# A change to a kernel

A Trainium2 kernel in Tile. Each change is traced through the code before it is run; then its result is given, and at the end why.

## The inputs

From the reference program:

~~~python
D_MODEL = 1024
BATCH = 1
SEQ = 1024
DEPTH = 2
N_MIXERS = 2
N_HEADS = 8
QK_HEAD_DIM = 128
V_HEAD_DIM = 128
KV_RANK = 256
IDX_HEADS = 8
IDX_HEAD_DIM = 64
TOPK_MAX = 256
Q_BLOCK = 128
A_IN = N_HEADS * QK_HEAD_DIM + KV_RANK + IDX_HEADS * IDX_HEAD_DIM + IDX_HEAD_DIM + IDX_HEADS
GMLP_HALF = 2 * D_MODEL
GMLP_GROUPS = 8
GMLP_GROUP_DIM = GMLP_HALF // GMLP_GROUPS
CHUNK = 128
D_FF = -(-8 * D_MODEL // (3 * 256)) * 256
N_MOD = 6
EPS = 1e-6
N_A = (DEPTH + 1) // 2
N_B = DEPTH // 2
kernel_name = 'hybrid_dsa_gmlp_swiglu_adaln'
_drawn_inputs = setup_inputs
def setup_inputs(seed: int = 0) -> dict:
    key = jax.random.key(seed)
    ks = jax.random.split(key, 24)
    f32 = jnp.float32
    nrm = lambda k, shape, s: jax.random.normal(k, shape, f32) * s
    D = D_MODEL
    return {
        'x': nrm(ks[0], (BATCH, SEQ, D), 1.0),
        'c': nrm(ks[1], (BATCH, D), 1.0),
        'mod_w': nrm(ks[2], (DEPTH, D, N_MOD * D), 0.5 * D ** -0.5),
        'mod_b': nrm(ks[3], (DEPTH, N_MOD * D), 0.02),
        'norm_mix_g': 1.0 + nrm(ks[4], (DEPTH, D), 0.02),
        'norm_ffn_g': 1.0 + nrm(ks[5], (DEPTH, D), 0.02),
        'a_w_in': nrm(ks[6], (N_A, D, A_IN), D ** -0.5),
        'a_g_kv': 1.0 + nrm(ks[7], (N_A, KV_RANK), 0.02),
        'a_g_kidx': 1.0 + nrm(ks[8], (N_A, IDX_HEAD_DIM), 0.02),
        'a_b_kidx': nrm(ks[9], (N_A, IDX_HEAD_DIM), 0.02),
        'a_w_uk': nrm(ks[10], (N_A, N_HEADS, QK_HEAD_DIM, KV_RANK), QK_HEAD_DIM ** -0.5),
        'a_w_uv': nrm(ks[11], (N_A, N_HEADS, KV_RANK, V_HEAD_DIM), KV_RANK ** -0.5),
        'a_w_o': nrm(ks[12], (N_A, N_HEADS * V_HEAD_DIM, D), (N_HEADS * V_HEAD_DIM) ** -0.5),
        'b_w_in': nrm(ks[13], (N_B, D, 2 * GMLP_HALF), D ** -0.5),
        'b_ln_g': 1.0 + nrm(ks[14], (N_B, GMLP_HALF), 0.02),
        'b_ln_b': nrm(ks[15], (N_B, GMLP_HALF), 0.02),
        'b_w_s': nrm(ks[16], (N_B, GMLP_GROUPS, CHUNK, CHUNK), 0.5 * CHUNK ** -0.5),
        'b_b_s': 1.0 + nrm(ks[17], (N_B, GMLP_GROUPS, CHUNK), 0.1),
        'b_w_out': nrm(ks[18], (N_B, GMLP_HALF, D), GMLP_HALF ** -0.5),
        'ffn_w_gate': nrm(ks[19], (DEPTH, D, D_FF), D ** -0.5),
        'ffn_w_up': nrm(ks[20], (DEPTH, D, D_FF), D ** -0.5),
        'ffn_w_down': nrm(ks[21], (DEPTH, D_FF, D), D_FF ** -0.5),
        'final_g': 1.0 + nrm(ks[22], (D,), 0.02),
    }
def setup_inputs(seed=0):
    import zlib
    import numpy as np
    out = dict(_drawn_inputs(seed))
    spreads = {}
    factors = {'norm_mix_g': 6.774,
     'norm_ffn_g': 6.822,
     'a_g_kv': 8.0,
     'a_g_kidx': 8.0,
     'a_b_kidx': 8.0,
     'b_ln_g': 47.854,
     'b_ln_b': 47.556,
     'final_g': 8.227,
     'b_b_s': 3.395}
    for name, (base, spread) in spreads.items():
        noise = np.random.default_rng([zlib.crc32(name.encode()), seed]).standard_normal(out[name].shape)
        drawn = base * np.exp(spread * noise) if base else spread * noise
        out[name] = __import__('jax').numpy.asarray(drawn.astype(out[name].dtype))
    for name, factor in factors.items():
        out[name] = (out[name] * factor).astype(out[name].dtype)
    return out
~~~

## The kernel

This version passes the check below.

~~~python
from contextlib import ExitStack
import concourse.bass as bass
import concourse.tile as tile
from concourse import mybir
from concourse.masks import make_identity
from concourse._compat import with_exitstack
F32 = mybir.dt.float32
F32R = mybir.dt.float32r
BF16 = mybir.dt.bfloat16
I32 = mybir.dt.int32
I16 = mybir.dt.int16
AF = mybir.ActivationFunctionType
ALU = mybir.AluOpType
PSUM = bass.MemoryType.PSUM
DRAM = bass.MemoryType.DRAM
P = 128
D = 1024
T = 1024
KT = 8
CW = 512
NH = 8
NB = 8
TOPK = 256
FT = 22
GE = 16
EPS = 1e-6
NEG = -3.0e38
ATT_SCALE = 128 ** -0.5
IDX_SCALE = (8 ** -0.5) * (64 ** -0.5)
VSTEP = (1, 2)
V_MODB, V_NMIX, V_NFFN, V_FIN, V_GKV, V_LNG, V_LNB, V_N = 0, 96, 112, 128, 136, 138, 154, 170
@with_exitstack
def trunk(ctx, tc, xT, c, modT, vec, kgb, w_idx, w_a, wuk, wuv, wo, wg, wu, wd,
          bwu, bwv, bwo, bws, bbs, outT):
    nc = tc.nc
    PE, DVE, ACT, POOL, SP = nc.tensor, nc.vector, nc.scalar, nc.gpsimd, nc.sync
    cst = ctx.enter_context(tc.tile_pool(name="cst", bufs=1))
    pg = ctx.enter_context(tc.tile_pool(name="pg", bufs=37))
    wrp = ctx.enter_context(tc.tile_pool(name="wrp", bufs=2))
    wsp = ctx.enter_context(tc.tile_pool(name="wsp", bufs=8))
    tmp = ctx.enter_context(tc.tile_pool(name="tmp", bufs=4))
    sm = ctx.enter_context(tc.tile_pool(name="sm", bufs=4))
    psa = ctx.enter_context(tc.tile_pool(name="psa", bufs=4, space=PSUM))
    psb = ctx.enter_context(tc.tile_pool(name="psb", bufs=4, space=PSUM))
    drm = ctx.enter_context(tc.tile_pool(name="drm", bufs=1, space=DRAM))
    def page(name, dt=F32):
        return pg.tile([P, 1024], dt, name=name, tag="pg")
    def t2(name, dt=F32):
        return tmp.tile([P, CW], dt, name=name, tag="t2")
    def pa(name):
        return psa.tile([P, CW], F32, name=name, tag="pa")
    def pb(name):
        return psb.tile([P, CW], F32, name=name, tag="pb")
    def hl(name):
        t = pg.tile([P, 2, CW], F32R, name=name, tag="pg")
        return t[:, 0, :], t[:, 1, :]
    def f(ap):
        return ap.bitcast(F32)
    def split_w(src, n, name, pool=None, eng=None, rpool=None):
        pl_, tag = pool or (wsp, "ws")
        rp, rtag = rpool or (wrp, "wr")
        r = rp.tile([P, 1024], F32, name=name + "r", tag=rtag)
        SP.dma_start(r[:, :n], src)
        h = pl_.tile([P, 1024], F32R, name=name + "h", tag=tag)
        l = pl_.tile([P, 1024], F32R, name=name + "l", tag=tag)
        ACT.copy(h[:, :n], r[:, :n])
        (eng or DVE).tensor_sub(l[:, :n], r[:, :n], f(h[:, :n]))
        return h, l
    def kslices(hl, n, w=P):
        h, l = hl
        return [(h[:, k * w:(k + 1) * w], l[:, k * w:(k + 1) * w]) for k in range(n)]
    def mm3(ps, st, mv, first, last):
        sh, sl = st
        mh, ml = mv
        PE.matmul(ps, sh, mh, start=first, stop=False)
        PE.matmul(ps, sh, ml, start=False, stop=False)
        PE.matmul(ps, sl, mh, start=False, stop=last)
    def acc_mm(ps, sts, mvs):
        n = len(sts)
        for i in range(n):
            mm3(ps, sts[i], mvs[i], i == 0, i == n - 1)
    def evac(ps, hi, lo):
        ACT.copy(hi, ps)
        DVE.tensor_sub(lo, ps, f(hi))
    ident = cst.tile([P, P], F32, name="ident")
    make_identity(nc, ident)
    ones = cst.tile([P, P], F32, name="ones")
    DVE.memset(ones, 1.0)
    V = cst.tile([P, V_N], F32, name="V")
    SP.dma_start(V, vec)
    cb = page("cb")
    SP.dma_start(cb, c.to_broadcast([P, D]))
    cact = page("cact")
    ACT.activation(cact, cb, AF.Silu)
    modv = [cst.tile([P, 48], F32, name=f"modv{l}") for l in range(2)]
    asc = [[cst.tile([P, KT], F32, name=f"asc{l}{s}") for s in range(2)] for l in range(2)]
    def mod_dot(l, j, m=None):
        if m is None:
            m = wrp.tile([P, 1024], F32, name="md", tag="wr")
        SP.dma_start(m, modT[l, j])
        dot = sm.tile([P, 1], F32, name="dot")
        DVE.scalar_tensor_tensor(m, m, 1.0, cact, op0=ALU.mult, op1=ALU.mult, accum_out=dot)
        DVE.tensor_add(modv[l][:, j:j + 1], dot, V[:, V_MODB + 48 * l + j:V_MODB + 48 * l + j + 1])
    def mod_a(l, s, k):
        gcol = (V_NFFN if s else V_NMIX) + 8 * l + k
        j = 24 * s + 8 + k
        DVE.scalar_tensor_tensor(asc[l][s][:, k:k + 1], modv[l][:, j:j + 1], 1.0, V[:, gcol:gcol + 1],
                                 op0=ALU.add, op1=ALU.mult)
    def rsqrt_small(v, n):
        s = sm.tile([P, 8], F32, name="rs_s")
        ACT.activation(s[:, :n], v, AF.Sqrt)
        y0 = sm.tile([P, 8], F32, name="rs_y0")
        DVE.reciprocal(y0[:, :n], s[:, :n])
        t = sm.tile([P, 8], F32, name="rs_t")
        DVE.tensor_mul(t[:, :n], y0[:, :n], y0[:, :n])
        DVE.scalar_tensor_tensor(t[:, :n], t[:, :n], -0.5, v, op0=ALU.mult, op1=ALU.mult)
        y = sm.tile([P, 8], F32, name="rs_y")
        DVE.scalar_tensor_tensor(y[:, :n], t[:, :n], 1.5, y0[:, :n], op0=ALU.add, op1=ALU.mult)
        return y
    def rstd_bcast(xs, n_feat, acc=None, sqs=None):
        st = pb("st")
        if acc is None:
            acc = tmp.tile([P, CW], F32, name="acc", tag="acc", bufs=1)
        for k, x in enumerate(xs):
            if k == 0:
                ACT.activation(acc, x, AF.Square)
            else:
                sq = sqs[k] if sqs else t2("sq")
                ACT.activation(sq, x, AF.Square)
                DVE.tensor_add(acc, acc, sq)
        v = sm.tile([P, 8], F32, name="var")
        for b in range(4):
            PE.matmul(st[:, b:b + 1], acc[:, b * P:(b + 1) * P], ones[:, 0:1], start=True, stop=True)
        DVE.tensor_scalar(v[:, :4], st[:, :4], 1.0 / n_feat, EPS, op0=ALU.mult, op1=ALU.add)
        y = rsqrt_small(v[:, :4], 4)
        dg = t2("dg")
        DVE.tensor_mul(dg.rearrange("p (b t) -> p b t", b=4), ident[:, None, :].to_broadcast([P, 4, P]),
                       y[:, :4, None].to_broadcast([P, 4, P]))
        rb = pb("rb")
        PE.matmul(rb, ones, dg, start=True, stop=True)
        return rb
    def norm_k(x, rb, a, sh, k):
        xr = t2("xr")
        DVE.tensor_mul(xr, x, rb)
        h = t2("hf")
        ACT.activation(h, xr, AF.Identity, scale=a[:, k:k + 1], bias=sh[:, k:k + 1])
        hi, lo = hl("h")
        ACT.copy(hi, h)
        (POOL if k % 2 else DVE).tensor_sub(lo, h, f(hi))
        return hi, lo
    def norm_chunk(xp, ch, a, sh):
        cs = slice(ch * CW, ch * CW + CW)
        rb = rstd_bcast([x[:, cs] for x in xp], D)
        return [norm_k(xp[k][:, cs], rb, a, sh, k) for k in range(KT)]
    x0 = [page("x0") for _ in range(KT)]
    for ch in range(2):
        for k in range(KT):
            SP.dma_start(x0[k][:, ch * CW:(ch + 1) * CW], xT[k, :, ch * CW:(ch + 1) * CW])
    rbs = page("rbs")
    acc0 = page("acc0")
    sq0 = [page("sq0") for _ in range(KT)]
    for ch in range(2):
        cs = slice(ch * CW, ch * CW + CW)
        ACT.copy(rbs[:, cs], rstd_bcast([x[:, cs] for x in x0], D, acc0[:, cs], [t[:, cs] for t in sq0]))
    def mod_first(k):
        mod_dot(0, 8 + k, page("md"))
        mod_dot(0, k, page("md"))
        mod_a(0, 0, k)
    mod_first(0)
    wis = kslices(split_w(w_idx, 8 * 72, "wi", pool=(pg, "pg"), rpool=(pg, "pg")), KT, 72)
    wqi = [kslices(split_w(w_a[10 + i], 1024, "wqi", eng=POOL, rpool=(pg, "pg")), KT) for i in range(4)]
    h0 = [[], []]
    kwp = [psa.tile([P, CW], F32, name="kw_ps", tag="pa") for _ in range(2)]
    qip = {(0, 0): pa("qi_ps"), (1, 0): pa("qi_ps")}
    for i in range(4):
        qip[i, 1] = pb("qi_ps")
    Q0 = 256
    def q_in(hlk, ch):
        return [t[:, Q0:] for t in hlk] if ch == 0 else hlk
    for k in range(KT):
        for ch in range(2):
            cs = slice(ch * CW, ch * CW + CW)
            h0[ch].append(norm_k(x0[k][:, cs], rbs[:, cs], asc[0][0], modv[0][:, 0:8], k))
        if k + 1 < KT:
            mod_first(k + 1)
        for ch in range(2):
            mm3(kwp[ch][:72], wis[k], h0[ch][k], k == 0, k == KT - 1)
        for (i, ch), p in qip.items():
            n = CW if ch else CW - Q0
            mm3(p[:, :n], wqi[i][k], q_in(h0[ch][k], ch), k == 0, k == KT - 1)
    kw = page("kw")
    for ch in range(2):
        DVE.tensor_copy(kw[:72, ch * CW:(ch + 1) * CW], kwp[ch][:72])
    qiA = [page("qiA", F32R) for _ in range(2)]
    qiB = [page("qiB", F32R) for _ in range(4)]
    def q_slot(h, ch):
        if ch == 0:
            return qiA[h // 4][:, (h % 4) * 256:(h % 4 + 1) * 256]
        return qiB[h // 2][:, (h % 2) * CW:(h % 2 + 1) * CW]
    def q_out(i, ch, p):
        n = CW if ch else CW - Q0
        q0, q1 = q_slot(2 * i, ch), q_slot(2 * i + 1, ch)
        ACT.copy(q0[0:64], p[0:64, :n])
        DVE.tensor_sub(q0[64:128], p[0:64, :n], f(q0[0:64]))
        ACT.copy(q1[64:128], p[64:128, :n])
        DVE.tensor_sub(q1[0:64], p[64:128, :n], f(q1[64:128]))
    for (i, ch), p in qip.items():
        q_out(i, ch, p)
    for i in range(2, 4):
        p = pa("qi_ps")
        acc_mm(p[:, :CW - Q0], wqi[i], [q_in(a, 0) for a in h0[0]])
        q_out(i, 0, p)
    wc = [kslices(split_w(w_a[8 + i], 1024, "wc", eng=POOL), KT) for i in range(2)]
    knat = page("knat")
    kn = knat[:, :NB * 72].rearrange("p (b d) -> p b d", b=NB)
    for ch in range(2):
        p = pb("kn_ps")
        for b in range(4):
            PE.transpose(p[:, b * 72:(b + 1) * 72], kw[:72, (ch * 4 + b) * P:(ch * 4 + b + 1) * P], ident[:72, :72])
        DVE.tensor_copy(knat[:, ch * 288:(ch + 1) * 288], p[:, :288])
    gb = cst.tile([P, 2, 64], F32, name="gb")
    SP.dma_start(gb, kgb.to_broadcast([P, 128]).rearrange("p (a d) -> p a d", a=2))
    mv = cst.tile([P, NB, 2], F32, name="mv")
    for b in range(NB):
        st6 = sm.tile([P, 6], F32, name="st6")
        DVE.bn_stats(st6, kn[:, b, 0:64])
        DVE.bn_aggr(mv[:, b, :], st6)
    kv_ = sm.tile([P, NB], F32, name="kvar")
    DVE.tensor_scalar(kv_, mv[:, :, 1], EPS, None, op0=ALU.add)
    kr = rsqrt_small(kv_, NB)
    kdup = page("kdup")
    kd = kdup.rearrange("p (b u d) -> p b u d", b=NB, u=2)
    for b in range(NB):
        DVE.tensor_scalar(kd[:, b, 0, :], kn[:, b, 0:64], mv[:, b, 0:1], kr[:, b:b + 1],
                          op0=ALU.subtract, op1=ALU.mult)
    DVE.tensor_mul(kd[:, :, 0, :], kd[:, :, 0, :], gb[:, 0:1, :].to_broadcast([P, NB, 64]))
    DVE.tensor_add(kd[:, :, 1, :], kd[:, :, 0, :], gb[:, 1:2, :].to_broadcast([P, NB, 64]))
    DVE.tensor_copy(kd[:, :, 0, :], kd[:, :, 1, :])
    aw = cst.tile([P, NB, 8], F32, name="aw")
    sg = cst.tile([P, NB, 8], F32, name="sg")
    DVE.tensor_scalar(sg, kn[:, :, 64:72], 0.0, 2.0, op0=ALU.is_ge, op1=ALU.mult)
    DVE.tensor_scalar(sg, sg, -1.0, None, op0=ALU.add)
    DVE.scalar_tensor_tensor(aw, kn[:, :, 64:72], IDX_SCALE, sg, op0=ALU.mult, op1=ALU.mult)
    kiH, kiL = page("kiH", F32R), page("kiL", F32R)
    for ch in range(2):
        p = pb("kT_ps")
        for b in range(4):
            PE.transpose(p[:, b * P:(b + 1) * P], kdup[:, (ch * 4 + b) * P:(ch * 4 + b + 1) * P], ident)
        evac(p, kiH[:, ch * CW:(ch + 1) * CW], kiL[:, ch * CW:(ch + 1) * CW])
    ckv = [(page("ch", F32R), page("cl", F32R)) for _ in range(2)]
    def ckv_chunk(ch):
        cs = slice(ch * CW, ch * CW + CW)
        craw = page("cr").rearrange("p (a t) -> p a t", a=2)
        for i in range(2):
            p = pb("c_ps")
            acc_mm(p, wc[i], h0[ch])
            ACT.copy(craw[:, i, :], p)
        rb = rstd_bcast([craw[:, i, :] for i in range(2)], 256)
        for i in range(2):
            cr = craw[:, i, :]
            DVE.scalar_tensor_tensor(cr, cr, V[:, V_GKV + i:V_GKV + i + 1], rb, op0=ALU.mult, op1=ALU.mult)
            ACT.copy(ckv[i][0][:, cs], cr)
            POOL.tensor_sub(ckv[i][1][:, cs], cr, f(ckv[i][0][:, cs]))
    ckv_chunk(0)
    blocks = list(range(2, NB))
    ng = len(blocks)
    groups = ((0, 1), (2, 3), (4, 5))
    sc, bias = {}, {}
    p24 = page("sc")
    sc[2], sc[4] = p24[:, :384], p24[:, 384:1024]
    for qb in (3, 5):
        sc[qb] = page("sc")[:, :(qb + 1) * P]
    for qb in (6, 7):
        sc[qb] = wsp.tile([P, 1024], F32, name="scw", tag="ws")[:, :(qb + 1) * P]
    for qbs in ((3, 2, 1, 0), (5, 4), (7, 6)):
        t = pg.tile([P, 2048], BF16, name="bias", tag="pg")
        o = 0
        for qb in qbs:
            bias[qb] = t[:, o:o + (qb + 1) * P]
            o += (qb + 1) * P
    for qb in range(2):
        n = (qb + 1) * P
        POOL.memset(bias[qb], 0.0)
        dgn = bias[qb][:, qb * P:n]
        POOL.affine_select(out=dgn, in_=dgn, compare_op=ALU.is_ge, fill=NEG, base=0,
                           pattern=[[-1, P]], channel_multiplier=1)
    def idx_scores(qb):
        n = (qb + 1) * P
        s_ = sc[qb]
        for s0 in range(0, n, CW):
            w = min(CW, n - s0)
            for h in range(8):
                p = pa("lg_ps")
                c0 = (qb - 4) * P if qb >= 4 else (qb - 2) * P
                q = q_slot(h, qb // 4)[:, c0:c0 + P]
                PE.matmul(p[:, :w], q, kiH[:, s0:s0 + w], start=True, stop=False)
                PE.matmul(p[:, :w], q, kiL[:, s0:s0 + w], start=False, stop=True)
                r = p
                ACT.activation(r[:, :w], p[:, :w], AF.Relu, scale=aw[:, qb, h:h + 1])
                if h == 0:
                    DVE.tensor_scalar(s_[:, s0:s0 + w], r[:, :w], sg[:, qb, 0:1], None, op0=ALU.mult)
                else:
                    DVE.scalar_tensor_tensor(s_[:, s0:s0 + w], r[:, :w], sg[:, qb, h:h + 1], s_[:, s0:s0 + w],
                                             op0=ALU.mult, op1=ALU.add)
        dgn = s_[:, qb * P:n]
        POOL.affine_select(out=dgn, in_=dgn, compare_op=ALU.is_ge, fill=NEG, base=0,
                           pattern=[[-1, P]], channel_multiplier=1)
    er = pg.tile([P, 2, 1024], BF16, name="er", tag="pg")
    cnt = cst.tile([P, ng], F32, name="cnt")
    sgn = cst.tile([P, ng], F32, name="sgn")
    nth = cst.tile([P, ng], F32, name="nth")
    cand = cst.tile([P, ng], I32, name="cand")
    rej = cst.tile([P, ng], I32, name="rej")
    need = cst.tile([P, ng], F32, name="need")
    lim = cst.tile([P, ng], F32, name="lim")
    for i, qb in enumerate(blocks):
        POOL.memset(lim[:, i:i + 1], float(2 * TOPK - (qb + 1) * P))
    def count_ge(i, th):
        DVE.tensor_scalar(bias[blocks[i]], sc[blocks[i]], th, None, op0=ALU.is_ge, op1=ALU.add,
                          accum_out=cnt[:, i:i + 1])
    def topk_high(g):
        gs = slice(g[0], g[-1] + 1)
        for i in g:
            count_ge(i, 0.0)
        DVE.tensor_scalar(cand[:, gs], cnt[:, gs], float(TOPK), -1.0, op0=ALU.is_lt, op1=ALU.mult)
        DVE.tensor_scalar(cand[:, gs], cand[:, gs], 1 << 30, None, op0=ALU.bitwise_xor)
        for bit in range(30, 15, -1):
            DVE.tensor_scalar(nth[:, gs], f(cand[:, gs]), -0.999999, -2.0 ** -125, op0=ALU.mult, op1=ALU.add)
            for i in g:
                hw = sc[blocks[i]].bitcast(BF16).rearrange("p (n u) -> p n u", u=2)[:, :, 1]
                ACT.activation(bias[blocks[i]], hw, AF.Sign, bias=nth[:, i:i + 1], scale=1.0,
                               accum_out=sgn[:, i:i + 1])
            DVE.tensor_tensor(rej[:, gs], sgn[:, gs], lim[:, gs], op=ALU.is_lt)
            DVE.tensor_scalar(rej[:, gs], rej[:, gs], float(1 << bit), None, op0=ALU.mult)
            DVE.scalar_tensor_tensor(cand[:, gs], rej[:, gs], 1 << (bit - 1), cand[:, gs],
                                     op0=ALU.bitwise_xor, op1=ALU.bitwise_xor)
    def topk_low(g):
        gs = slice(g[0], g[-1] + 1)
        for bit in range(15, -1, -1):
            for i in g:
                count_ge(i, f(cand[:, i:i + 1]))
            DVE.tensor_scalar(rej[:, gs], cnt[:, gs], float(TOPK), float(1 << bit), op0=ALU.is_lt, op1=ALU.mult)
            DVE.scalar_tensor_tensor(cand[:, gs], rej[:, gs], (1 << bit) >> 1, cand[:, gs],
                                     op0=ALU.bitwise_xor, op1=ALU.bitwise_xor)
        for i in g:
            qb = blocks[i]
            n = (qb + 1) * P
            th = f(cand[:, i:i + 1])
            e, rk = er[:, 0, :n], er[:, 1, :n].bitcast(I16)
            DVE.tensor_scalar(bias[qb], sc[qb], th, None, op0=ALU.is_gt, op1=ALU.add, accum_out=cnt[:, i:i + 1])
            DVE.tensor_scalar(need[:, i:i + 1], cnt[:, i:i + 1], -1.0, float(TOPK), op0=ALU.mult, op1=ALU.add)
            DVE.tensor_scalar(e, sc[qb], th, None, op0=ALU.is_equal)
            DVE.tensor_tensor_scan(rk, e, e, 0.0, op0=ALU.add, op1=ALU.bypass)
            DVE.scalar_tensor_tensor(e, rk, need[:, i:i + 1], e, op0=ALU.is_le, op1=ALU.mult)
            DVE.scalar_tensor_tensor(bias[qb], bias[qb], -1.0, e, op0=ALU.add, op1=ALU.add)
            ACT.activation(bias[qb], bias[qb], AF.Copy, scale=-NEG)
    q_d = drm.tile([NH, P, T], F32, name="q_d")
    o_d = drm.tile([NH, P, CW], F32, name="o_d")
    WQ = {}
    def q_load(h):
        if h < NH:
            WQ[h] = kslices(split_w(w_a[h], 1024, "wq", eng=POOL), KT)
    def q_proj(h):
        w = WQ[h]
        q = wsp.tile([P, 1024], F32, name="qT", tag="ws")
        for ch in range(2):
            p = pb("q_ps")
            acc_mm(p, w, h0[ch])
            ACT.copy(q[:, ch * CW:(ch + 1) * CW], p)
        SP.dma_start(q_d[h], q)
        q_load(h + 1)
    mod_q = [(0, j) for j in range(16, 48)] + [(1, j) for j in range(48)]
    def filler(n=3, pages=False):
        for _ in range(n):
            if mod_q:
                mod_dot(*mod_q.pop(0), page("md") if pages else None)
    q_load(0)
    for i in groups[0]:
        idx_scores(blocks[i])
    for i in groups[2]:
        idx_scores(blocks[i])
    ckv_chunk(1)
    for h in range(0, 1):
        q_proj(h)
    for i in groups[1]:
        idx_scores(blocks[i])
    for h in range(1, 8):
        q_proj(h)
    topk_high(groups[0])
    topk_high(groups[2])
    topk_low(groups[0])
    topk_high(groups[1])
    topk_low(groups[2])
    topk_low(groups[1])
    def split_pg(src, n, name):
        r = wrp.tile([P, 1024], F32, name=name + "r", tag="wr")
        SP.dma_start(r[:, :n], src)
        h, l = hl(name)
        ACT.copy(h[:, :n], r[:, :n])
        POOL.tensor_sub(l[:, :n], r[:, :n], f(h[:, :n]))
        return h, l
    K = [[None] * NH for _ in range(2)]
    VV = [[None] * 4 for _ in range(2)]
    def prep(h, ch):
        cs = slice(ch * CW, ch * CW + CW)
        hp = h // 2
        wk = kslices(split_pg(wuk[h], 256, "wk"), 2)
        K[ch][h] = kh, kl = hl("k")
        p = pa("k_ps")
        acc_mm(p, wk, [(a[:, cs], b[:, cs]) for a, b in ckv])
        evac(p, kh, kl)
        if h % 2 == 0:
            wv = kslices(split_pg(wuv[hp], 512, "wv"), 2, 256)
            VV[ch][hp] = vh, vl = page("vh", F32R), page("vl", F32R)
            for b2 in range(2):
                p = pa("v_ps")
                for s in range(2):
                    b = 4 * ch + 2 * b2 + s
                    acc_mm(p[:, s * 256:(s + 1) * 256],
                           [(hh[:, b * P:(b + 1) * P], ll[:, b * P:(b + 1) * P]) for hh, ll in ckv], wv)
                evac(p, vh[:, b2 * CW:(b2 + 1) * CW], vl[:, b2 * CW:(b2 + 1) * CW])
        q = t2("q")
        SP.dma_start(q, q_d[h, :, cs])
        qh, ql = hl("q")
        ACT.copy(qh, q)
        POOL.tensor_sub(ql, q, f(qh))
        return qh, ql
    def scores(h, ch, q, Sp):
        qh, ql = q
        for qs in range(4):
            qb = 4 * ch + qs
            n = (qb + 1) * P
            if n > CW or qs in (0, 3):
                S = wsp.tile([P, 1024], F32, name="S", tag="ws")
                off = 0
            else:
                off = qs * (qs + 1) // 2 * P
            S_ = S[:, off:off + n]
            Sp.append(S_)
            nm = sm.tile([P, 4], F32, name="nm")
            for ci, s0 in enumerate(range(0, n, CW)):
                w_ = min(CW, n - s0)
                kh, kl = K[ci][h]
                p = pa("s_ps")
                mm3(p[:, :w_], (qh[:, qs * P:(qs + 1) * P], ql[:, qs * P:(qs + 1) * P]),
                    (kh[:, :w_], kl[:, :w_]), True, True)
                DVE.tensor_tensor_reduce(S_[:, s0:s0 + w_], p[:, :w_], bias[qb][:, s0:s0 + w_], 1.0,
                                         (nm[:, 0:1] if ci else NEG), ALU.add, ALU.max,
                                         accum_out=nm[:, ci:ci + 1])
                lastc = ci
            DVE.tensor_scalar(nm[:, 2:3], nm[:, lastc:lastc + 1], -ATT_SCALE, None, op0=ALU.mult)
            den = sm.tile([P, 2], F32, name="den")
            ACT.activation(S_, S_, AF.Exp, bias=nm[:, 2:3], scale=ATT_SCALE, accum_out=den[:, 0:1])
            DVE.reciprocal(den[:, 1:2], den[:, 0:1])
            ACT.activation(S_, S_, AF.Copy, scale=den[:, 1:2])
            yield
    oB = []
    def values(h, ch, Sp):
        nsb = 4 * (ch + 1)
        po = pa("o_ps")
        for sb in range(nsb):
            q0 = max(0, sb - 4 * ch)
            p = pb("pt_ps")
            for qs in range(q0, 4):
                PE.transpose(p[:, qs * P:(qs + 1) * P], Sp[qs][:, sb * P:(sb + 1) * P], ident)
            c0 = q0 * P
            ph, pl = hl("pT")
            ACT.copy(ph[:, c0:], p[:, c0:])
            DVE.tensor_sub(pl[:, c0:], p[:, c0:], f(ph[:, c0:]))
            vo = (sb % 4) * 256 + (h % 2) * P
            vh, vl = VV[sb // 4][h // 2]
            mm3(po[:, c0:], (vh[:, vo:vo + P], vl[:, vo:vo + P]),
                (ph[:, c0:], pl[:, c0:]), sb == 0, sb == nsb - 1)
            yield
        if ch:
            oh, ol = hl("o")
            evac(po, oh, ol)
            oB.append((oh, ol))
        else:
            o = t2("o")
            ACT.copy(o, po)
            SP.dma_start(o_d[h], o)
    units = [(h, ch) for ch in range(2) for h in range(NH)]
    qs_ = {0: prep(*units[0])}
    Sps = {}
    def steps(g, n):
        for _ in range(n):
            next(g, None)
    for u in range(len(units) + 1):
        if u + 1 < len(units):
            qs_[u + 1] = prep(*units[u + 1])
        sg_ = vg_ = None
        if u < len(units):
            Sps[u] = []
            sg_ = scores(*units[u], qs_.pop(u), Sps[u])
        if u:
            vg_ = values(*units[u - 1], Sps.pop(u - 1))
        for _ in range(5):
            if vg_ is not None:
                steps(vg_, VSTEP[units[u - 1][1]])
            if sg_ is not None:
                steps(sg_, 1)
        if vg_ is not None:
            steps(vg_, 10)
        if u < len(units) and units[u][1]:
            filler(3)
    for k in range(KT):
        mod_a(0, 1, k)
    x1 = [page("x1") for _ in range(KT)]
    def residual(ps, xk, ch, gate, src=None):
        cs = slice(ch * CW, ch * CW + CW)
        DVE.scalar_tensor_tensor(xk[:, cs], ps, gate, (xk[:, cs] if src is None else src), op0=ALU.mult, op1=ALU.add)
    h1 = [None, None]
    for ch in range(2):
        if ch == 0:
            os_ = []
            for h in range(NH):
                o = t2("o")
                SP.dma_start(o, o_d[h])
                oh, ol = hl("o")
                ACT.copy(oh, o)
                POOL.tensor_sub(ol, o, f(oh))
                os_.append((oh, ol))
        else:
            os_ = oB
        for m in range(KT):
            w = kslices(split_w(wo[m], 1024, "wo", eng=POOL), KT)
            xs = t2("xs")
            SP.dma_start(xs, xT[m, :, ch * CW:(ch + 1) * CW])
            p = pa("y_ps")
            acc_mm(p, w, os_)
            residual(p, x1[m], ch, modv[0][:, 16 + m:17 + m], xs)
        h1[ch] = norm_chunk(x1, ch, asc[0][1], modv[0][:, 24:32])
    def ffn(l, x, h, pieces, filler):
        f0 = 0
        for pi, nf in enumerate(pieces):
            act = [[None] * nf for _ in range(2)]
            def gate_up(i, ch, w):
                pgt = pa("g_ps")
                acc_mm(pgt, w[0], h[ch])
                s = t2("sil")
                ACT.activation(s, pgt, AF.Silu)
                pu = pb("u_ps")
                acc_mm(pu, w[1], h[ch])
                DVE.tensor_mul(s, s, pu)
                ah, al = hl("act")
                ACT.copy(ah, s)
                POOL.tensor_sub(al, s, f(ah))
                act[ch][i] = (ah, al)
            def load(i):
                return [kslices(split_w(src[l, f0 + i], 1024, "wgu"), KT) for src in (wg, wu)]
            skew = 2 if pi == 0 else 1
            for i0 in range(0, nf, skew):
                idx = list(range(i0, min(nf, i0 + skew)))
                ws = [load(i) for i in idx]
                for ch in range(2):
                    for i, w in zip(idx, ws):
                        gate_up(i, ch, w)
                for i in idx:
                    filler()
            last = pi == len(pieces) - 1
            for chs in ([[0], [1]] if last else [[0, 1]]):
                for m in range(KT):
                    w = kslices(split_w(wd[l, m, :, f0 * P:(f0 + nf) * P], nf * P, "wd"), nf)
                    for ch in chs:
                        p = pa("d_ps")
                        acc_mm(p, w, act[ch])
                        residual(p, x[m], ch, modv[l][:, 40 + m:41 + m])
                if last:
                    yield chs[0]
            f0 += nf
    PIECES = [6, 6, 5, 5]
    h2 = [None, None]
    for ch in ffn(0, x1, h1, PIECES, filler):
        if ch == 0:
            while mod_q:
                mod_dot(*mod_q.pop(0))
            for s in range(2):
                for k in range(KT):
                    mod_a(1, s, k)
        h2[ch] = norm_chunk(x1, ch, asc[1][0], modv[1][:, 0:8])
    z_d = drm.tile([NB, P, 2 * D], F32, name="z_d")
    st = cst.tile([P, NB, 4, 6], F32, name="zst")
    for fc in range(4):
        wv = []
        for k2 in range(4):
            w = split_w(bwv[fc, k2], 1024, "wbv", pool=(pg, "pg") if fc % 2 else None)
            wv += kslices(w, 2, 512)
        for b in range(NB):
            p = pb("z_ps")
            o = (b % 4) * P
            acc_mm(p, [(hh[:, o:o + P], ll[:, o:o + P]) for hh, ll in h2[b // 4]], wv)
            z = t2("z")
            ACT.activation(z, p, AF.Gelu)
            DVE.bn_stats(st[:, b, fc, :], z)
            SP.dma_start(z_d[b, :, fc * CW:(fc + 1) * CW], z)
    zmv = cst.tile([P, NB, 2], F32, name="zmv")
    for b in range(NB):
        DVE.bn_aggr(zmv[:, b, :], st[:, b].rearrange("p a s -> p (a s)"))
    zv = sm.tile([P, NB], F32, name="zvar")
    DVE.tensor_scalar(zv, zmv[:, :, 1], EPS, None, op0=ALU.add)
    zr_ = rsqrt_small(zv, NB)
    zr = cst.tile([P, NB], F32, name="zr")
    DVE.tensor_copy(zr, zr_)
    h3 = [None, None]
    for g in range(8):
        ws3 = pg.tile([P, 8, P], F32, name="ws3", tag="pg")
        wc = sm.tile([P, 2, P], F32R, name="wc", bufs=2)
        SP.dma_start(ws3[:, 0, :], bws[:, g * P:(g + 1) * P])
        POOL.affine_select(out=ws3[:, 0, :], in_=ws3[:, 0, :], compare_op=ALU.is_ge, fill=0.0, base=0,
                           pattern=[[1, P]], channel_multiplier=-1)
        SP.dma_start(ws3[:, 2, :], bbs[:, g * P:(g + 1) * P].to_broadcast([P, P]))
        ACT.copy(wc[:, 0, :], ws3[:, 0, :])
        DVE.tensor_sub(wc[:, 1, :], ws3[:, 0, :], f(wc[:, 0, :]))
        p = pb("rw_ps")
        PE.matmul(p[:, :P], ones, ws3[:, 0, :], start=True, stop=True)
        ACT.copy(ws3[:, 1, :], p[:, :P])
        vn = []
        for i in range(2):
            zg = page("zg")
            vh_, vl_ = page("vnh", F32R), page("vnl", F32R)
            src = z_d[i * 4:(i + 1) * 4, :, g * 256:(g + 1) * 256].rearrange("b p e -> p b e")
            SP.dma_start(zg.rearrange("p (b e) -> p b e", b=4), src)
            for b in range(4):
                DVE.tensor_scalar(zg[:, b * 256:(b + 1) * 256], zg[:, b * 256:(b + 1) * 256],
                                  zmv[:, i * 4 + b, 0:1], zr[:, i * 4 + b:i * 4 + b + 1],
                                  op0=ALU.subtract, op1=ALU.mult)
            ACT.copy(vh_, zg)
            POOL.tensor_sub(vl_, zg, f(vh_))
            vn.append((vh_, vl_))
        ys = [[None, None], [None, None]]
        for e in range(2):
            j = 2 * g + e
            b2 = ws3[:, 3 + e, :]
            DVE.scalar_tensor_tensor(b2, ws3[:, 1, :], V[:, V_LNB + j:V_LNB + j + 1], ws3[:, 2, :],
                                     op0=ALU.mult, op1=ALU.add)
            wus = kslices(split_w(bwu[j], 1024, "wbu"), KT)
            for ch in range(2):
                pu = pa("bu_ps")
                acc_mm(pu, wus, h2[ch])
                u = t2("u")
                ACT.activation(u, pu, AF.Gelu)
                pm = pb("mx_ps")
                for b in range(4):
                    o = b * 256 + e * P
                    mm3(pm[:, b * P:(b + 1) * P], (vn[ch][0][:, o:o + P], vn[ch][1][:, o:o + P]),
                        (wc[:, 0, :], wc[:, 1, :]), True, True)
                y = t2("y")
                DVE.scalar_tensor_tensor(y.rearrange("p (b t) -> p b t", b=4), pm.rearrange("p (b t) -> p b t", b=4),
                                         V[:, V_LNG + j:V_LNG + j + 1], b2[:, None, :].to_broadcast([P, 4, P]),
                                         op0=ALU.mult, op1=ALU.add)
                DVE.tensor_mul(y, y, u)
                yh, yl = hl("y")
                ACT.copy(yh, y)
                DVE.tensor_sub(yl, y, f(yh))
                ys[ch][e] = (yh, yl)
        last = g == 7
        for chs in ([[0], [1]] if last else [[0, 1]]):
            for m4 in range(2):
                w = split_w(bwo[m4, g], 1024, "wbo")
                for mi in range(4):
                    m = m4 * 4 + mi
                    wm = [(w[0][:, (mi * 2 + k) * P:(mi * 2 + k + 1) * P],
                           w[1][:, (mi * 2 + k) * P:(mi * 2 + k + 1) * P]) for k in range(2)]
                    for ch in chs:
                        p = pa("bo_ps")
                        acc_mm(p, wm, ys[ch])
                        residual(p, x1[m], ch, modv[1][:, 16 + m:17 + m])
            if last:
                h3[chs[0]] = norm_chunk(x1, chs[0], asc[1][1], modv[1][:, 24:32])
    for ch in ffn(1, x1, h3, PIECES, lambda: None):
        cs = slice(ch * CW, ch * CW + CW)
        rb = rstd_bcast([x[:, cs] for x in x1], D)
        for k in range(KT):
            o = t2("o")
            DVE.scalar_tensor_tensor(o, x1[k][:, cs], V[:, V_FIN + k:V_FIN + k + 1], rb, op0=ALU.mult, op1=ALU.mult)
            SP.dma_start(outT[k, :, cs], o)
def _layout(i):
    import numpy as np
    def ca(a):
        return np.ascontiguousarray(a)
    def wt(w, width=128):
        k, m = w.shape
        return ca(w.reshape(k // 128, 128, m // width, width).transpose(2, 1, 0, 3)).reshape(m // width, 128, -1)
    def cols(v):
        return np.reshape(v, (-1, 128)).T
    i = {k: np.asarray(v) for k, v in i.items()}
    a = {}
    a["xT"] = ca(i["x"][0].T).reshape(8, 128, 1024)
    a["c"] = ca(i["c"].reshape(1, 1024))
    a["modT"] = ca(i["mod_w"].transpose(0, 2, 1)).reshape(2, 48, 128, 1024)
    a["vec"] = ca(np.concatenate([cols(i[n]) for n in (
        "mod_b", "norm_mix_g", "norm_ffn_g", "final_g", "a_g_kv", "b_ln_g", "b_ln_b")], axis=1))
    a["kgb"] = ca(np.concatenate([i["a_g_kidx"], i["a_b_kidx"]], axis=1))
    win = i["a_w_in"][0]
    a["w_idx"] = ca(win[:, 1792:1864].reshape(8, 128, 72).transpose(1, 0, 2)).reshape(128, 576)
    a["w_a"] = wt(win[:, :1792])
    uk = i["a_w_uk"][0]
    a["wuk"] = ca(uk.transpose(0, 2, 1).reshape(8, 2, 128, 128).transpose(0, 2, 1, 3)).reshape(8, 128, 256)
    uv = i["a_w_uv"][0]
    a["wuv"] = ca(uv.reshape(4, 2, 2, 128, 128).transpose(0, 3, 2, 1, 4)).reshape(4, 128, 512)
    a["wo"] = wt(i["a_w_o"][0])
    a["wg"] = np.stack([wt(i["ffn_w_gate"][l]) for l in range(2)])
    a["wu"] = np.stack([wt(i["ffn_w_up"][l]) for l in range(2)])
    a["wd"] = np.stack([wt(i["ffn_w_down"][l]) for l in range(2)])
    bi = i["b_w_in"][0]
    a["bwu"] = wt(bi[:, :2048])
    bv = bi[:, 2048:].reshape(4, 2, 128, 4, 512)
    a["bwv"] = ca(bv.transpose(3, 0, 2, 1, 4)).reshape(4, 4, 128, 1024)
    bo = i["b_w_out"][0].reshape(8, 2, 128, 2, 4, 128)
    a["bwo"] = ca(bo.transpose(3, 0, 2, 4, 1, 5)).reshape(2, 8, 128, 1024)
    a["bws"] = ca(i["b_w_s"][0].transpose(2, 0, 1)).reshape(128, 1024)
    a["bbs"] = ca(i["b_b_s"].reshape(1, 1024))
    return a
def kernel(**inputs):
    import numpy as np
    import concourse.bacc as bacc
    from concourse.bass_utils import run_bass_kernel_spmd
    arrays = _layout(inputs)
    nc = bacc.Bacc("TRN2", target_bir_lowering=False, num_devices=1)
    args = [nc.dram_tensor(n, a.shape, mybir.dt.from_np(a.dtype), kind="ExternalInput").ap()
            for n, a in arrays.items()]
    args.append(nc.dram_tensor("outT", (8, 128, 1024), F32, kind="ExternalOutput").ap())
    with tile.TileContext(nc) as tc:
        trunk(tc, *args)
    r = run_bass_kernel_spmd(nc, [arrays], core_ids=[0])
    o = np.asarray(r.results[0]["outT"])
    return np.ascontiguousarray(o.reshape(1024, 1024).T).reshape(1, 1024, 1024)
~~~

## The check

Each version is built for the chip and then run in the instruction-level simulator with its race detector on. The run must end, and the outputs must be finite and agree with the reference within bounds. A version can fail by a data race, a semaphore race, a deadlock, NaN or inf, wrong values, a read of memory that it has not written, or a refusal by the build. The simulator fills memory that was never written with NaN and refuses most reads of bytes that still belong to an earlier tile. Tile gives a tile its slot at its first write; tiles of one tag take their slots in the order in which the code first writes them, while other ready work may be reordered; a deadlock over slots is found when the kernel is built.

## Change 1, to the kernel above

~~~diff
--- before.py
+++ after.py
@@ -28,6 +28,11 @@
 ATT_SCALE = 128 ** -0.5
 IDX_SCALE = (8 ** -0.5) * (64 ** -0.5)
 VSTEP = (1, 2)
+SKEW = 2
+G_MIX = (2, 8, 4)
+G_FFN = (2, 4, 4)
+G_OT = 6
+G_ST = 2
 V_MODB, V_NMIX, V_NFFN, V_FIN, V_GKV, V_LNG, V_LNB, V_N = 0, 96, 112, 128, 136, 138, 154, 170
 @with_exitstack
 def trunk(ctx, tc, xT, c, modT, vec, kgb, w_idx, w_a, wuk, wuv, wo, wg, wu, wd,
@@ -36,13 +41,19 @@
     PE, DVE, ACT, POOL, SP = nc.tensor, nc.vector, nc.scalar, nc.gpsimd, nc.sync
     cst = ctx.enter_context(tc.tile_pool(name="cst", bufs=1))
     pg = ctx.enter_context(tc.tile_pool(name="pg", bufs=37))
-    wrp = ctx.enter_context(tc.tile_pool(name="wrp", bufs=2))
-    wsp = ctx.enter_context(tc.tile_pool(name="wsp", bufs=8))
-    tmp = ctx.enter_context(tc.tile_pool(name="tmp", bufs=4))
     sm = ctx.enter_context(tc.tile_pool(name="sm", bufs=4))
     psa = ctx.enter_context(tc.tile_pool(name="psa", bufs=4, space=PSUM))
     psb = ctx.enter_context(tc.tile_pool(name="psb", bufs=4, space=PSUM))
     drm = ctx.enter_context(tc.tile_pool(name="drm", bufs=1, space=DRAM))
+    grp = ExitStack()
+    def group(nwr, nws, nt, tag="t2"):
+        nonlocal wrp, wsp, tmp
+        grp.close()
+        wrp = grp.enter_context(tc.tile_pool(name="wrp", bufs=nwr))
+        wsp = grp.enter_context(tc.tile_pool(name="wsp", bufs=nws))
+        tmp = grp.enter_context(tc.tile_pool(name="tmp", bufs=nt))
+    wrp = wsp = tmp = None
+    group(2, 8, 4)
     def page(name, dt=F32):
         return pg.tile([P, 1024], dt, name=name, tag="pg")
     def t2(name, dt=F32):
@@ -82,6 +93,8 @@
     def evac(ps, hi, lo):
         ACT.copy(hi, ps)
         DVE.tensor_sub(lo, ps, f(hi))
+    SUM_ENG = {1: POOL, 2: POOL, 5: DVE, 6: POOL, 7: POOL}
+    LO_ENG = {1: DVE, 2: DVE, 3: DVE, 4: POOL, 5: DVE, 6: DVE, 7: POOL}
     ident = cst.tile([P, P], F32, name="ident")
     make_identity(nc, ident)
     ones = cst.tile([P, P], F32, name="ones")
@@ -510,7 +523,151 @@
     def residual(ps, xk, ch, gate, src=None):
         cs = slice(ch * CW, ch * CW + CW)
         DVE.scalar_tensor_tensor(xk[:, cs], ps, gate, (xk[:, cs] if src is None else src), op0=ALU.mult, op1=ALU.add)
-    h1 = [None, None]
+    g_d = drm.tile([FT, P, T], F32, name="g_d")
+    def ot(name):
+        return tmp.tile([P, CW], F32, name=name, tag="ot", bufs=G_OT)
+    def mv_new():
+        return {"raw": [], **{j: [] for j in range(1, 8)}}
+    def part(raw, op, other, k, eng):
+        hi, lo = hl("mv")
+        if op is None:
+            s = raw
+        else:
+            s = tmp.tile([P, CW], F32, name="ms", tag="st", bufs=G_ST)
+            eng.tensor_tensor(s, raw, other, op=op)
+        ACT.copy(hi, s)
+        (POOL if k % 2 else DVE).tensor_sub(lo, s, f(hi))
+        return hi, lo
+    def norm_raw(x, rb, a, sh, k, h):
+        xr = t2("xr")
+        DVE.tensor_mul(xr, x, rb)
+        ACT.activation(h, xr, AF.Identity, scale=a[:, k:k + 1], bias=sh[:, k:k + 1])
+    def moving(xp, ch, a, sh, B):
+        cs = slice(ch * CW, ch * CW + CW)
+        rb = rstd_bcast([x[:, cs] for x in xp], D)
+        for k in range(4):
+            if ch == 0:
+                r = page("hA")
+                r = r[:, :CW], r[:, CW:]
+                B["raw"].append(r)
+            else:
+                r = t2("hb"), t2("hd")
+            for i in range(2):
+                norm_raw(xp[k + 4 * i][:, cs], rb, a, sh, k + 4 * i, r[i])
+            if ch == 0:
+                B[2].append(part(r[0], None, None, k, None))
+                B[4].append(part(r[1], ALU.subtract, r[0], k, POOL))
+            else:
+                a_, c_ = B["raw"][k]
+                b_, d_ = r
+                B[3].append(part(b_, ALU.subtract, d_, k, DVE))
+                B[5].append(part(d_, None, None, k + 1, None))
+                B[1].append(part(a_, ALU.add, d_, k, DVE))
+                B[6].append(part(a_, ALU.add, b_, k + 1, POOL))
+                B[7].append(part(c_, ALU.add, d_, k, DVE))
+    def ffn(l, x, B, pieces, filler):
+        H = CW
+        def load(i):
+            r = []
+            for src in (wg, wu):
+                t = wrp.tile([P, 1024], F32, name="wgu", tag="wr")
+                SP.dma_start(t, src[l, i])
+                r += [t[:, :H], t[:, H:]]
+            return r
+        def combo(r, j, i):
+            a11, a12, a21, a22 = r
+            o = {3: (a11, None, None), 4: (a22, None, None), 5: (a11, a12, ALU.add), 2: (a21, a22, ALU.add),
+                 1: (a11, a22, ALU.add), 6: (a11, a21, ALU.subtract), 7: (a12, a22, ALU.subtract)}[j]
+            t = wsp.tile([P, 2, H], F32R, name="wst", tag="ws")
+            if o[1] is None:
+                s = o[0]
+            else:
+                s = tmp.tile([P, H], F32, name="wsum", tag="st", bufs=G_ST)
+                SUM_ENG[j].tensor_tensor(s, o[0], o[1], op=o[2])
+            ACT.copy(t[:, 0], s)
+            LO_ENG[j].tensor_sub(t[:, 1], s, f(t[:, 0]))
+            return [(t[:, 0, k * P:(k + 1) * P], t[:, 1, k * P:(k + 1) * P]) for k in range(4)]
+        def prod(ps, r, j, i, first=True):
+            w = combo(r, j, i)
+            for k in range(4):
+                sh, sl = w[k]
+                mh, ml = B[j][k]
+                PE.matmul(ps, sh, mh, start=first and k == 0, stop=False)
+                PE.matmul(ps, sh, ml, start=False, stop=False)
+                PE.matmul(ps, sl, mh, start=False, stop=k == 3)
+        def early(i, r):
+            p4, p2 = pa("p4"), pa("p2")
+            prod(p4, r, 4, i)
+            v = ot("v")
+            ACT.copy(v, p4)
+            prod(p2, r, 2, i)
+            uA = ot("uA")
+            DVE.tensor_add(uA, v, p2)
+            return p2, uA, v
+        def late(i, r, e):
+            p3 = pb("p3")
+            prod(p3, r, 3, i)
+            u = ot("u")
+            ACT.copy(u, p3)
+            p5 = pb("p5")
+            prod(p5, r, 5, i)
+            gB = ot("gB")
+            DVE.tensor_add(gB, u, p5)
+            ACT.activation(gB, gB, AF.Silu)
+            if e is None:
+                e = early(i, r)
+            p2, uA, v = e
+            DVE.tensor_sub(v, v, p5)
+            p1 = pb("p1")
+            prod(p1, r, 1, i)
+            DVE.tensor_add(u, u, p1)
+            prod(p2, r, 6, i, False)
+            DVE.tensor_sub(u, u, p2)
+            DVE.tensor_mul(u, u, gB)
+            SP.dma_start(g_d[i, :, CW:], u)
+            prod(p1, r, 7, i, False)
+            DVE.tensor_add(v, v, p1)
+            ACT.activation(v, v, AF.Silu)
+            DVE.tensor_mul(v, v, uA)
+            SP.dma_start(g_d[i, :, :CW], v)
+        rs = [load(i) for i in range(SKEW)]
+        es = [early(i, rs[i]) for i in range(SKEW)]
+        yield None
+        for i in range(FT):
+            late(i, rs[i] if i < SKEW else load(i), es[i] if i < SKEW else None)
+            filler()
+        starts = [sum(pieces[:i]) for i in range(len(pieces))]
+        def get(pi, i, ch):
+            r = t2("ga")
+            SP.dma_start(r, g_d[starts[pi] + i, :, ch * CW:(ch + 1) * CW])
+            hi, lo = hl("act")
+            ACT.copy(hi, r)
+            (POOL if i % 2 else DVE).tensor_sub(lo, r, f(hi))
+            return hi, lo
+        act = {}
+        todo = [(pi, i, ch) for pi, nf in enumerate(pieces) for ch in range(2) for i in range(nf)]
+        def fetch(n):
+            for _ in range(n):
+                if todo:
+                    k = todo.pop(0)
+                    act[k] = get(*k)
+        fetch(2 * pieces[0])
+        for pi, nf in enumerate(pieces):
+            f0 = starts[pi]
+            last = pi == len(pieces) - 1
+            for chs in ([[0], [1]] if last else [[0, 1]]):
+                for m in range(KT):
+                    w = kslices(split_w(wd[l, m, :, f0 * P:(f0 + nf) * P], nf * P, "wd"), nf)
+                    for ch in chs:
+                        p = pa("d_ps")
+                        acc_mm(p, w, [act[pi, i, ch] for i in range(nf)])
+                        residual(p, x[m], ch, modv[l][:, 40 + m:41 + m])
+                    if not last:
+                        fetch(2)
+                if last:
+                    yield chs[0]
+    PIECES = [6, 6, 5, 5]
+    M0 = mv_new()
     for ch in range(2):
         if ch == 0:
             os_ = []
@@ -530,48 +687,14 @@
             p = pa("y_ps")
             acc_mm(p, w, os_)
             residual(p, x1[m], ch, modv[0][:, 16 + m:17 + m], xs)
-        h1[ch] = norm_chunk(x1, ch, asc[0][1], modv[0][:, 24:32])
-    def ffn(l, x, h, pieces, filler):
-        f0 = 0
-        for pi, nf in enumerate(pieces):
-            act = [[None] * nf for _ in range(2)]
-            def gate_up(i, ch, w):
-                pgt = pa("g_ps")
-                acc_mm(pgt, w[0], h[ch])
-                s = t2("sil")
-                ACT.activation(s, pgt, AF.Silu)
-                pu = pb("u_ps")
-                acc_mm(pu, w[1], h[ch])
-                DVE.tensor_mul(s, s, pu)
-                ah, al = hl("act")
-                ACT.copy(ah, s)
-                POOL.tensor_sub(al, s, f(ah))
-                act[ch][i] = (ah, al)
-            def load(i):
-                return [kslices(split_w(src[l, f0 + i], 1024, "wgu"), KT) for src in (wg, wu)]
-            skew = 2 if pi == 0 else 1
-            for i0 in range(0, nf, skew):
-                idx = list(range(i0, min(nf, i0 + skew)))
-                ws = [load(i) for i in idx]
-                for ch in range(2):
-                    for i, w in zip(idx, ws):
-                        gate_up(i, ch, w)
-                for i in idx:
-                    filler()
-            last = pi == len(pieces) - 1
-            for chs in ([[0], [1]] if last else [[0, 1]]):
-                for m in range(KT):
-                    w = kslices(split_w(wd[l, m, :, f0 * P:(f0 + nf) * P], nf * P, "wd"), nf)
-                    for ch in chs:
-                        p = pa("d_ps")
-                        acc_mm(p, w, act[ch])
-                        residual(p, x[m], ch, modv[l][:, 40 + m:41 + m])
-                if last:
-                    yield chs[0]
-            f0 += nf
-    PIECES = [6, 6, 5, 5]
+        if ch == 0:
+            group(*G_FFN)
+        else:
+            F0 = ffn(0, x1, M0, PIECES, filler)
+            next(F0)
+        moving(x1, ch, asc[0][1], modv[0][:, 24:32], M0)
     h2 = [None, None]
-    for ch in ffn(0, x1, h1, PIECES, filler):
+    for ch in F0:
         if ch == 0:
             while mod_q:
                 mod_dot(*mod_q.pop(0))
@@ -579,6 +702,7 @@
                 for k in range(KT):
                     mod_a(1, s, k)
         h2[ch] = norm_chunk(x1, ch, asc[1][0], modv[1][:, 0:8])
+    group(*G_MIX)
     z_d = drm.tile([NB, P, 2 * D], F32, name="z_d")
     st = cst.tile([P, NB, 4, 6], F32, name="zst")
     for fc in range(4):
@@ -602,7 +726,7 @@
     zr_ = rsqrt_small(zv, NB)
     zr = cst.tile([P, NB], F32, name="zr")
     DVE.tensor_copy(zr, zr_)
-    h3 = [None, None]
+    M1 = mv_new()
     for g in range(8):
         ws3 = pg.tile([P, 8, P], F32, name="ws3", tag="pg")
         wc = sm.tile([P, 2, P], F32R, name="wc", bufs=2)
@@ -667,14 +791,20 @@
                         acc_mm(p, wm, ys[ch])
                         residual(p, x1[m], ch, modv[1][:, 16 + m:17 + m])
             if last:
-                h3[chs[0]] = norm_chunk(x1, chs[0], asc[1][1], modv[1][:, 24:32])
-    for ch in ffn(1, x1, h3, PIECES, lambda: None):
+                if chs[0] == 0:
+                    group(*G_FFN)
+                else:
+                    F1 = ffn(1, x1, M1, PIECES, lambda: None)
+                    next(F1)
+                moving(x1, chs[0], asc[1][1], modv[1][:, 24:32], M1)
+    for ch in F1:
         cs = slice(ch * CW, ch * CW + CW)
         rb = rstd_bcast([x[:, cs] for x in x1], D)
         for k in range(KT):
             o = t2("o")
             DVE.scalar_tensor_tensor(o, x1[k][:, cs], V[:, V_FIN + k:V_FIN + k + 1], rb, op0=ALU.mult, op1=ALU.mult)
             SP.dma_start(outT[k, :, cs], o)
+    grp.close()
 def _layout(i):
     import numpy as np
     def ca(a):
~~~

### Trace

1. Hunks in order.
 - Constants: `SKEW = 2`, `G_MIX = (2, 8, 4)`, `G_FFN = (2, 4, 4)`, `G_OT = 6`, `G_ST = 2`.
 - Pools: `wrp`, `wsp`, `tmp` move into `group(nwr, nws, nt)`, which closes and reopens them.
 - Engine tables `SUM_ENG`, `LO_ENG`.
 - New DRAM tile `g_d`; tags "ot" and "st" in `tmp`; `part`, `moving`; an `ffn` that forms seven products, with PSUM tags "pa" and "pb", weight tags "wr" and "ws".
 - Call sites for both layers: `group(*G_FFN)`, `next(F0)`, `moving`, `group(*G_MIX)`, `F1`.
 - A final `grp.close()`.

2. Names. `nonlocal wrp, wsp, tmp` needs bindings in `trunk`; `wrp = wsp = tmp = None` supplies them, before `group(2, 8, 4)`. Helpers such as `split_w` and `t2` look the names up when called, so they use the current pools. The pools lie after `sm`, `psa`, `psb`, `drm` and close in reverse order. This closes.

3. Space. Old group per partition: wr 2×4096, ws 8×4096, t2 4×2048, acc 2048, which is 51200 bytes. FFN group: wr 2×4096 = 8192, ws 4×4096 = 16384, t2 8192, acc 2048, ot 6×2048 = 12288, st 2×2048 = 4096, again 51200. The mix group has the slot counts of the old one (2, 8, 4). No growth, so the build has no new space reason to refuse.

4. Is the algebra right? Wg and wu tiles hold k-slices of 128 columns, so `t[:, :H]` is K half 0 and `t[:, H:]` is K half 1: a11, a12 are gate, a21, a22 are up. Moving parts: B2 = b11, B4 = b21−b11, B3 = b12−b22, B5 = b22, B1 = b11+b22, B6 = b11+b12, B7 = b21+b22. Weight 6 is `a11 - a21`, the negated usual factor. `prod(p2, r, 6, i, False)` makes p2 = M2−M6, and `u` = M3+M1−(M2−M6), the up result of chunk 1. `v` = M4−M5+(M1+M7), the gate result of chunk 0. `uA` = M4+M2 and `gB` = M3+M5 are the other two. Values are sound.

5. Does the resumed accumulation work? `p2` and `p1` are whole banks of [128, 512] fp32. The first product clears with `start=first and k == 0` and later ones add with start False. The Trainium skill's PSUM page says that last_mm has no effect and that a synchronised read of a partial sum in mid-group is allowed. No other tile holds the bank meanwhile. `DVE.tensor_add(u, u, p1)` precedes product 7 as a write-after-read pair that Tile orders. This closes.

6. Operand legality. `DVE.tensor_add(uA, v, p2)`, `DVE.tensor_sub(v, v, p5)` and the rest take one PSUM input each. POOL entries in `SUM_ENG` and `LO_ENG` touch only SBUF (`s`, `t`, halves of wr tiles). No refusal here.

7. Pages of tag "pg", 37 slots. Before `moving` of chunk 1: x1 8, hA 4, B2 and B4 8, total 20; oB is done. Each k adds five parts and frees one hA. At k = 0 the peak is 25, then 24; at k = 3 it is 32+5 = 37, then 36. It fits exactly.

8. PSUM tags in the skew. `early(0)` and `early(1)` take p4, p2, p4, p2, four "pa" slots; both p2 remain. `late(0)` takes p3, p5, p1 from "pb" only. `late(2)` takes p4, p2 anew after `late(0)` has released its p2. This fits. "ot": v0, uA0, v1, uA1, then u0, gB0 make six of six, and the end of `late(0)` frees four. This fits too.

9. Now tag "wr", with `nwr` = 2. `rs = [load(i) for i in range(SKEW)]` calls `load(0)` and `load(1)`. Each writes two tiles: `t = wrp.tile([P, 1024], F32, name="wgu", tag="wr")` followed by `SP.dma_start(t, src[l, i])`. So four tiles, wg0, wu0, wg1, wu1, are asked for. Earlier "wr" tiles of the wo loop release normally after their splits. wg0 takes one slot, wu0 the other. wg1 needs one of them back.

10. When is wg0 released? After its last reader. `early(0)` reads it not at all: j = 4 uses a22, and j = 2 uses a21 and a22, all from wu0. The readers of wg0 are j = 3 (`a11`), 5, 1, 6 and 7, all inside `late(0, rs[0], es[0])`. wu0 is also read by 1, 6 and 7 there. So neither slot returns until most of `late(0)` has run.

11. Can `late(0)` run ahead of `early(1)`? Its combos write `t = wsp.tile([P, 2, H], F32R, name="wst", tag="ws")`. Within tag "ws" the writing order is: early(0) j = 4, j = 2; early(1) j = 4, j = 2; then late(0) j = 3. Tiles of one tag are first written in code order, so late(0)'s first "ws" tile must come after early(1)'s two. early(1)'s j = 4 is `(a22, None, None)` of rs[1], read from wu1, which needs a "wr" slot. Tag "ot" forces the same order: `v` of early(1) comes before `u` of late(0).

12. The cycle is therefore: load(1) waits for the release of wg0 or wu0; that waits for late(0)'s combos; those wait for early(1)'s "ws" tiles to be written; those wait for load(1). Reordering cannot break it, because every link is a data dependence, a release or the order within one tag. No other reader of wg0 exists that could free it sooner.

13. Could another place supply a slot? `filler` also draws from "wr" through `mod_dot`, which only adds demand after late(0). The generator stops at `yield None` only after both `early` calls, and `moving` for chunk 1 uses no "wr" tile. Layer 1 repeats the same pattern with `group(*G_FFN)`. Nothing helps.

14. The remaining places look sound: `g_d` rows are written at all i before `get` reads them, since the fetches follow the loop in the code and Tile tracks them; `act` keys are fetched at least one piece ahead.

15. Weighing: arithmetic, space, PSUM and pages hold, while the four "wr" tiles held over two slots close a cycle on every schedule in the first FFN. The forecast is a deadlock over slots, found when the kernel is built.

Verdict before the run: it deadlocks (chance of passing: 4 in 100).

### Result

The version deadlocked.

~~~text
DeadlockException: Deadlock detected!
Tile wgu_5833 (needed by I-5834, InstDMACopy from kernel.py::574) is waiting for a slot of tag 'wr' of pool 'wrp' (bufs=2); all of that tag's slots are held by wgu_5829, wgu_5831.
Tile hd_5988 (needed by I-5994, InstActivation from kernel.py::544) is waiting for a slot of tag 't2' of pool 'tmp' (bufs=4); all of that tag's slots are held by hb_5956, hb_5987, hd_5957, xr_5992.
If the tiles on a line above must be live at the same time, raise bufs= for their tag or give some of them another tag.
  line 854, in kernel: with tile.TileContext(nc) as tc:
~~~

## Trying a fix

Steps 9 to 12 found this: `wgu_5829` and `wgu_5831` are wg0 and wu0 filling tag "wr" (bufs=2), `wgu_5833` is wg1. The "t2" line follows: early(1)'s "st" tile precedes `moving`'s, delaying its releases. Both layers need four "wr" slots; two "ws" slots can pay for them.

~~~diff
--- before.py
+++ after.py
@@ -31,5 +31,5 @@
 SKEW = 2
 G_MIX = (2, 8, 4)
-G_FFN = (2, 4, 4)
+G_FFN = (4, 2, 4)
 G_OT = 6
 G_ST = 2
~~~

Four "wr" slots hold both skewed loads, so early(1) can run before late(0). The group stays at 51200 bytes, because two 4096-byte slots move from "ws". Two "ws" slots suffice: each product holds one weight tile and `split_w` holds two. The remaining risk is a fault in the resumed PSUM sums, the pool reopenings or the 37 pages that the deadlock hid; the counts above speak for a pass. Chance of passing: 80 in 100.

The patched version stopped with an error in the simulator.

~~~text
RuntimeError: I-6144: start=False matmul into p2_5838 outside an open accumulation group in that PSUM bank (none started, already stopped, or the data belongs to another group): missing start=True?
~~~

### A second try, on top of the first

The run shows the slot deadlock gone; the build completed and a second fault that it hid now shows. `p2_5838` is a `p2` from `early`. Product 2 ends with `stop=k == 3`, which closes its accumulation group. Then `prod(p2, r, 6, i, False)` calls matmuls with start False on that bank, so the simulator finds its group already stopped. Step 5 covered the chip's bits but missed this check. `prod(p1, r, 7, i, False)` makes the same slip after product 1. A repair can give each resumed product an open group. Leaving the first groups open would make `DVE.tensor_add(uA, v, p2)` and `DVE.tensor_add(u, u, p1)` read unfinished groups. Fresh banks for products 6 and 7 avoid that: each starts, stops and is summed by DVE.

~~~diff
--- before.py
+++ after.py
@@ -622,10 +622,14 @@
             prod(p1, r, 1, i)
             DVE.tensor_add(u, u, p1)
-            prod(p2, r, 6, i, False)
             DVE.tensor_sub(u, u, p2)
+            p6 = pa("p6")
+            prod(p6, r, 6, i)
+            DVE.tensor_sub(u, u, p6)
             DVE.tensor_mul(u, u, gB)
             SP.dma_start(g_d[i, :, CW:], u)
-            prod(p1, r, 7, i, False)
             DVE.tensor_add(v, v, p1)
+            p7 = pb("p7")
+            prod(p7, r, 7, i)
+            DVE.tensor_add(v, v, p7)
             ACT.activation(v, v, AF.Silu)
             DVE.tensor_mul(v, v, uA)
~~~

Every product now opens and closes its own group, and the sums stay M3+M1−M2+M6 and M4−M5+M1+M7. In "pa" the two early p2 leave two of four slots for p6; in "pb" p3, p5, p1 and p7 make four. No SBUF tile is added and each new operation reads one PSUM input. A later fault, in the down projection or layer 1, could still show; the counts make a pass likely. Chance of passing: 84 in 100.

The patched version passed the check.

The run confirms both patches together, deadlock and resumed sums; the patched version was not run on a chip. Four "wr" slots cure the deadlock. Fresh banks cure the second fault for the check. That second patch meets a rule of the simulator only: by the PSUM page of the Trainium skill a stopped group keeps its written-bits, so the resumed sums would have added correctly on a chip. The patches give up two "ws" slots for weight tiles loaded ahead, and the summing of products 6 and 7 inside the banks of 2 and 1. The parameter `first` of `prod` now serves nothing.

## Why change 1 failed

One rule decides the deadlock. Tiles of one tag are first written in code order, as given with the check; so a tile held for a reader that queues behind a tile that itself waits for that slot never leaves it. The old lines were safe because `split_w` consumed each raw tile at once.

Behind the deadlock lay a second fault: the simulator requires that these matmuls with start False find their accumulation group open in that bank, as its error shows. `acc_mm` ended each group on its last matmul and never resumed it.

On a chip. The build stops while the instructions are being ordered, so no program exists and nothing reaches a chip.

The trace in hindsight. Steps 9 to 12 decided the first fault.

Step 5 closed too early: it weighed the chip's rule for `last_mm`, but the simulator refuses the resumed groups here, which were stopped. Step 15's "PSUM" therefore did not hold for the check.

Step 7 is false: "total 20" omits `cact`, which `mod_dot` still reads. 80 entries of `mod_q` less 24 leave 56, so layer 0 starts chunk 1 at 21 pages. Its "32+5 = 37, then 36" is also wrong: four parts make 33+4 = 37; the sum for B[7] frees hA before its page is written, so the count ends at 37. It still fits.

Step 14's "at least one piece ahead" fails for piece 0, fetched directly before use.

The patched version bears out the sums of step 4, with products 6 and 7 in banks of their own.

To carry over. When a change loads raw tiles ahead and keeps them for a later phase, count the tiles held until their last reader against the tag's slots, and check whether that reader must queue, in another shared tag, behind work that needs the missing tile. When a matmul resumes a PSUM sum with start False, check also that its accumulation group was not stopped before.
